# A change to a kernel

A Trainium2 kernel in Tile for eight cores. Each change is traced through the code before it is run; then its result is given, and at the end why.

## The inputs

From the reference program:

~~~python
D_MODEL = 1024
BATCH = 1
SEQ = 1024
DEPTH = 2
GRID_W = 64
CTX_LEN = 256
N_MIXERS = 4
ATT_HEADS = 8
ATT_DK = 64
ATT_DV = 2 * ATT_DK
ATT_QK_WIDTH = ATT_HEADS * 2 * ATT_DK
ATT_WIDTH = ATT_HEADS * ATT_DV
Q_BLOCK = 128
ROPE_BASE = 10000.0
CONF_WIDTH = D_MODEL
CONF_KW = 31
SC_WIDTH = D_MODEL
SC_KW = 3
POOL_WIDTH = D_MODEL
POOL_WINDOWS = (2, 4, 8, 16)
POOL_GROUP = POOL_WIDTH // len(POOL_WINDOWS)
DEEPNORM_ALPHA = (2 * DEPTH) ** 0.25
DEEPNORM_BETA = (8 * DEPTH) ** -0.25
LN_EPS = 1e-5
kernel_name = "hybrid_interleaved_diffusion_block"
_drawn_inputs = setup_float32
def setup_float32(seed: int = 0) -> dict:
    key = jax.random.key(0)
    ks = iter(jax.random.split(key, 64))
    nrm = lambda shape, s: jax.random.normal(next(ks), shape, jnp.float32) * s
    nA, nB, nC, nD = (_layers_of_kind(k) for k in range(N_MIXERS))
    D = D_MODEL
    return {
        "x": nrm((BATCH, SEQ, D), 1.0),
        "c": nrm((BATCH, D), 1.0),
        "ctx": nrm((BATCH, CTX_LEN, D), 1.0),
        "c_ctx": nrm((D,), 1.0),
        "mod_w": nrm((DEPTH, D, 3 * D), D ** -0.5),
        "mod_b": nrm((DEPTH, 3 * D), 0.02),
        "ln_g": 1.0 + nrm((DEPTH, D), 0.05),
        "ln_b": nrm((DEPTH, D), 0.02),
        "attn_w_in": nrm((nA, D, 2 * ATT_QK_WIDTH + 2 * ATT_WIDTH), D ** -0.5),
        "attn_w_out": nrm((nA, ATT_WIDTH, D), ATT_WIDTH ** -0.5 * DEEPNORM_BETA),
        "attn_lambda_q1": nrm((nA, ATT_DK), 0.1),
        "attn_lambda_k1": nrm((nA, ATT_DK), 0.1),
        "attn_lambda_q2": nrm((nA, ATT_DK), 0.1),
        "attn_lambda_k2": nrm((nA, ATT_DK), 0.1),
        "attn_subln_g": 1.0 + nrm((nA, ATT_DV), 0.05),
        "conf_w_in": nrm((nB, D, 3 * CONF_WIDTH), D ** -0.5),
        "conf_dw_w": nrm((nB, CONF_KW, CONF_WIDTH), CONF_KW ** -0.5),
        "conf_dw_b": nrm((nB, CONF_WIDTH), 0.02),
        "conf_ln_g": 1.0 + nrm((nB, CONF_WIDTH), 0.05),
        "conf_ln_b": nrm((nB, CONF_WIDTH), 0.02),
        "conf_w_out": nrm((nB, CONF_WIDTH, D), CONF_WIDTH ** -0.5 * DEEPNORM_BETA),
        "sc_w_in": nrm((nC, D, 4 * SC_WIDTH), D ** -0.5),
        "sc_conv_w": nrm((nC, SC_KW, SC_WIDTH), SC_KW ** -0.5),
        "sc_w_out": nrm((nC, SC_WIDTH, D), SC_WIDTH ** -0.5 * DEEPNORM_BETA),
        "pool_w_in": nrm((nD, D, 2 * POOL_WIDTH), D ** -0.5),
        "pool_w_group": nrm((nD, len(POOL_WINDOWS), POOL_GROUP, POOL_GROUP), POOL_GROUP ** -0.5),
        "pool_scale": 1.0 + nrm((nD, POOL_WIDTH), 0.1),
        "pool_w_out": nrm((nD, POOL_WIDTH, D), POOL_WIDTH ** -0.5 * DEEPNORM_BETA),
    }
def setup_float32(seed=0):
    import zlib
    import numpy as np
    out = dict(_drawn_inputs(seed))
    spreads = {}
    factors = {'mod_b': 5.643,
     'attn_lambda_q1': 200.0,
     'attn_lambda_q2': 45.952,
     'attn_lambda_k2': 23.464,
     'attn_subln_g': 8.0,
     'conf_dw_b': 8.0,
     'conf_ln_g': 8.0,
     'conf_ln_b': 29.984}
    for name, (base, spread) in spreads.items():
        noise = np.random.default_rng([zlib.crc32(name.encode()), seed]).standard_normal(out[name].shape)
        drawn = base * np.exp(spread * noise) if base else spread * noise
        out[name] = __import__('jax').numpy.asarray(drawn.astype(out[name].dtype))
    for name, factor in factors.items():
        out[name] = (out[name] * factor).astype(out[name].dtype)
    return out
def setup_inputs():
    return {k: jnp.asarray(v).astype(jnp.bfloat16) for k, v in setup_float32(0).items()}
~~~

## The kernel

This version passes the check below. Parts that the changes do not touch are left out, as marked.

~~~python
import math
import numpy as np
import ml_dtypes
import concourse.bass as bass
from concourse import mybir
from concourse.libnrt import logical_to_physical_core_id, get_dma_mask_from_physical
BF = mybir.dt.bfloat16
F32 = mybir.dt.float32
AF = mybir.ActivationFunctionType
OP = mybir.AluOpType
AX = mybir.AxisListType
G = [list(range(8))]
# ... lines 13 to 18 stand in the diff
        "ctx": (None, W8, None),
        "mod_w": (None, None, W8),
        "mod_b": (None, W8),
        "conf_dw_w": (None, None, W8),
        "conf_dw_b": (None, W8),
    }
def _consts():
    bf = ml_dtypes.bfloat16
# ... lines 27 to 31 left out
    cos = np.concatenate([np.cos(ang).T] * 2, 0)
    sin = np.concatenate([np.sin(ang).T] * 2, 0)
    rm = np.zeros((128, 128), np.float32)
# ... lines 35 to 47 left out
    cf = np.concatenate([np.eye(128), np.ones((128, 128))], 1).astype(np.float32)
    return cb, cf, cos.astype(bf), sin.astype(bf)
def kernel(tc, ins, outs):
    nc = tc.nc
    out = outs[0]
    pid = nc.partition_id()
    cbn, cfn, cosn, sinn = _consts()
    d_cb = nc.inline_tensor(cbn, "k_cb")
    d_cf = nc.inline_tensor(cfn, "k_cf")
    d_cos = nc.inline_tensor(cosn, "k_cos")
    d_sin = nc.inline_tensor(sinn, "k_sin")
    with tc.sbuf_pool(name="sb", bufs=1) as sb, tc.sbuf_pool(name="wk", bufs=2) as wk, \
            tc.psum_pool(name="ps", bufs=1) as pp, \
            tc.manual_schedule(engines={mybir.EngineType.PE, mybir.EngineType.DVE, mybir.EngineType.Activation}):
        def S(shape, dt, name, tag=None):
            return sb.tile(shape, dt, name=name, tag=tag or name)
        def big():
            return pp.tile([128, 1024], F32, name="big", tag="big", bufs=2)
        def av(name):
            return pp.tile([128, 512], F32, name=name, tag="av", bufs=3)
        pre = [True]
        def misc(shape, dt):
            if pre[0]:
                return pp.tile(shape, dt, name="avm", tag="av", bufs=3)
            return pp.tile(shape, dt, name="misc", tag="misc", bufs=1)
# ... lines 73 to 77 left out
        cf = S([128, 256], F32, "cf")
        warm = S([128, 512], BF, "warm")
# ... lines 80 to 91 left out
        def fill(n):
            fp_ = pp.tile([128, 512], F32, name="fill", tag="misc", bufs=1)
            for _ in range(n):
                nc.tensor.matmul(fp_[:], lhsT=warm[:, 0:128], rhs=warm[:], start=True, stop=True)
        fill(5)
        wi = ins["attn_w_in"][0].rearrange("(k p) n -> p k n", p=128)
        wvz = S([128, 8, 256], BF, "wvz")
        wa = [S([128, 8, 128], BF, f"wa{j}") for j in range(2)]
        ld(out=wa[0][:], in_=wi[:, :, bass.ds(pid * 128, 128)])
        ident = cb[:, 0:128]
        rm = cb[:, 128:256]
# ... lines 103 to 105 left out
        onesb = cb[:, 300:428]
        identf = cf[:, 0:128]
        onesf = cf[:, 128:256]
        mm = nc.tensor.matmul
        negh = S([128, 1], F32, "negh")
        nc.gpsimd.memset(negh[:], -0.5)
        def tr(o, i, idn):
            mm(o, lhsT=i, rhs=idn, start=True, stop=True, is_transpose=True)
# ... lines 114 to 130 left out
        xal = S([128, 4, 8, 2, 160], BF, "xal", "xal")
        xall = [xal[:, j] for j in range(4)]
        colev = []
# ... lines 134 to 148 left out
        mcr = [S([128, 24, 2], F32, f"modc{l}") for l in range(2)]
        with tc.collective(replica_groups=G, shared_outs=[xal[:], mcr[0][:]], sems=5) as cc:
            def agx(j):
                return cc.remote_dma_broadcast_einops(xall[j], xT[:, 2 * j:2 * j + 2, :], remote_sem=cc.sems[j],
                                                      repeat="R p k f -> S p R k f")
            n0 = agx(0)
            nr = cc.remote_dma_broadcast_einops(mcr[0][:].rearrange("p (r i) w -> p r (i w)", i=3), col0[:], remote_sem=cc.sems[4], repeat="R p f -> S p R f")
            cc.wait_inc(cc.sems[4], nr, acquire=[mcr[0][:]], block_collective=True)
            n1, n2, n3 = agx(1), agx(2), agx(3)
            fence0 = cc.wait_inc(cc.sems[0], n0, acquire=[xall[0]])
            cc.wait_inc(cc.sems[1], n1, acquire=[xall[1]])
            cc.wait_inc(cc.sems[2], n2, acquire=[xall[2]])
            fence1 = cc.wait_inc(cc.sems[3], n3, acquire=[xall[3]])
        def after(inst, fence):
            tc.add_manual_dep(inst.ins, fence.ins.name, mybir.DependencyInfo(mybir.DependencyClass.Sync, mybir.DependencyReason.DATA))
# ... lines 164 to 284 stand in the diff
            nc.vector.tensor_scalar_add(ve[:, 0:n], var, eps)
            nc.gpsimd.tensor_tensor(out=dst, in0=ve[:, 0:n], in1=negh[:].to_broadcast([128, n]), op=OP.pow)
        def prep_mod1():
            col1 = modcol(1, mw1)
# ... lines 289 to 319 stand in the diff
            nlam = S([128, 1], F32, "nlam")
            nc.vector.scalar_tensor_tensor(nlam[:], le[:, 1:2], -0.2, le[:, 0:1], op0=OP.add, op1=OP.subtract)
# ... lines 322 to 328 stand in the diff
            acol = S([128, 8], F32, "acol")
            bcol = S([128, 8], F32, "bcol")
            nc.vector.tensor_mul(acol[:], vcol[:, 16:24], mc1[:, 8:16, 0])
# ... lines 332 to 342 stand in the diff
            nc.vector.tensor_copy(wcol[:], wps[:])
            w4 = S([128, 32, 32], BF, "w4")
            nc.gpsimd.tensor_tensor(out=w4[:], in0=wcol[:].unsqueeze(2).to_broadcast([128, 32, 32]),
                                    in1=e4.unsqueeze(1).to_broadcast([128, 32, 32]), op=OP.mult)
            u4 = S([128, 4, 1056], BF, "u4", "mw")
            nc.gpsimd.memset(u4[:, :, 0:16], 0.0)
            nc.gpsimd.memset(u4[:, :, 1036:1056], 0.0)
            W["w4"], W["u4"] = w4, u4
        def gfold(l, key, ks):
# ... lines 352 to 469 stand in the diff
        fill(3)
        st0 = S([128, 2, 6], F32, "st0")
        for h in range(2):
            for k in range(8):
                mm(xps[h][:], lhsT=yA[:, k, :], rhs=wo[:, k, 512 * h:512 * h + 512], start=False, stop=(k == 7))
            nc.vector.bn_stats(st0[:, h, :], xps[h][:])
        fill(7)
        mv0 = S([128, 2], F32, "mv0")
        nc.vector.bn_aggr(mv0[:], st0[:])
# ... lines 479 to 492 left out
        for k in range(8):
            src = tps2[k % 2][:, 128 * (k // 2):128 * (k // 2) + 128]
# ... lines 495 to 502 left out
        nc.gpsimd.tensor_tensor(out=x1[:], in0=x1[:], in1=b0r[:], op=OP.add)
        uT = S([128, 8, 128], BF, "uT", "hx2")
        for j in range(2):
            ga = av("ga")
            gg = av("gg")
            for dst, base in ((gg, 1024), (ga, 0)):
                for i in range(4):
                    c0 = base + 128 * (4 * j + i)
                    for k in range(8):
                        mm(dst[:, 128 * i:128 * i + 128], lhsT=wc[k][:, c0:c0 + 128], rhs=h1[k][:], start=(k == 0), stop=(k == 7))
            th = wk.tile([128, 512], F32, name="thg", tag="th")
# ... lines 514 to 519 stand in the diff
                dst = u4[32 * s:32 * s + 32, :, 15 - s:15 - s + 1024].rearrange("c g (R f) -> c g R f", R=8)
                n += cc.remote_dma_broadcast_einops(dst, uT[:], remote_sem=cc.sems[0],
# ... lines 522 to 537 stand in the diff
            if h == 0:
                sq = S([128, 8, 128], BF, "sq", "hx6")
            for j in range(8):
                for g in range(4):
                    mm(cps[32 * g:32 * g + 32, :], lhsT=w4[:, 8 * g + j, :], rhs=u4[:, g, 512 * h + 4 * j:512 * h + 4 * j + 512],
                       start=(j == 0), stop=(j == 7), tile_position=(0, 32 * g), skip_group_check=True)
            hs = slice(4 * h, 4 * h + 4)
            nc.scalar.activation(cv[:, hs, :].rearrange("p a b -> p (a b)"), cps[:], AF.Identity, bias=vcol[:, 32:33])
            nc.vector.tensor_mul(sq[:, hs, :], cv[:, hs, :], cv[:, hs, :])
        fill(4)
        stp = misc([128, 8, 2], F32)
        for k in range(8):
            for a, src in enumerate((cv, sq)):
                mm(stp[:, k, a:a + 1], lhsT=src[:, k, :], rhs=onesb[:, 0:1], start=(k == 0 and a == 0), stop=True,
                   skip_group_check=True)
# ... lines 553 to 557 left out
        with tc.collective(replica_groups=G, shared_outs=[ct[:], sta[:]], sems=2) as cc:
            n = cc.remote_dma_broadcast_einops(ct[:], cv[:], remote_sem=cc.sems[0], rearrange="R p S f -> S p R f")
            n2 = cc.remote_dma_broadcast_einops(sta[:], stl[:], remote_sem=cc.sems[1], rearrange="R p S f -> S p R f")
            cc.wait_inc(cc.sems[1], n2, acquire=[sta[:]])
            cc.wait_inc(cc.sems[0], n, acquire=[ct[:]])
# ... lines 563 to 567 left out
        nc.vector.scalar_tensor_tensor(va[:], me[:, 1:2], 1.0 / 1024, nm2[:], op0=OP.mult, op1=OP.add)
        rst = S([128, 2], F32, "rst")
        rsqrt_(rst[:, 0:1], va[:], EPS)
        nc.vector.scalar_tensor_tensor(rst[:, 1:2], me[:, 0:1], -1.0 / 1024, rst[:, 0:1], op0=OP.mult, op1=OP.mult)
        bps = misc([128, 256], F32)
        for a in range(2):
            mm(bps[:, 128 * a:128 * a + 128], lhsT=rst[:, a:a + 1].to_broadcast([128, 128]), rhs=identf, start=(a == 0),
               stop=True, skip_group_check=True)
        bst = S([128, 2, 128], BF, "bst")
# ... lines 577 to 583 stand in the diff
        fill(6)
        for h in range(2):
            sl = slice(4 * h, 4 * h + 4)
            nc.vector.tensor_mul(n1[:, sl, :], ct[:, sl, :], bst[:, 0:1, :].to_broadcast([128, 4, 128]))
# ... lines 588 to 597 stand in the diff
                for k in kk:
                    mm(fps[h][:], lhsT=y2[:, k, :], rhs=wco[:, k, sl], start=False, stop=(k == 7))
        st1 = S([128, 2, 6], F32, "st1")
        for h in range(2):
            nc.vector.bn_stats(st1[:, h, :], fps[h][:])
        mv1 = S([128, 2], F32, "mv1")
        nc.vector.bn_aggr(mv1[:], st1[:])
        rst1 = S([128, 1], F32, "rst1")
        rsqrt_(rst1[:], mv1[:, 1:2], EPS / (ALPHA * ALPHA))
        xf = S([128, 1024], BF, "xf", "asb")
# ... lines 608 to 618 left out
        with tc.collective(replica_groups=G, shared_outs=[wo[:]], sems=NP) as cc:
            for arm in tc.SwitchCoreId([mybir.EngineType.Pool], n=128):
# ... lines 621 to 624 left out
                if me_ == 0:
                    cc.wait_entry_barrier(synchronizes=[wo[:]])
                    tot = sum(bin(get_dma_mask_from_physical(logical_to_physical_core_id(base + r), ph)).count("1")
                              for r in range(1, 8))
                    for i in range(NP):
                        cc.wait_inc(cc.sems[i], tot, acquire=[wo[:, :, CW * i:CW * i + CW]])
                else:
                    for i in range(NP):
                        cs = slice(CW * i, CW * i + CW)
                        cc.remote_dma(wo[:, me_, cs], xf[:, cs], remote_sem=cc.sems[i], pid=ph % 8,
# ... lines 635 to 639 left out
~~~

## The check

Each version is built for the chip and then run in the instruction-level simulator with its race detector on. The run must end, and the outputs must be finite and agree with the reference within bounds. A version can fail by a data race, a semaphore race, a deadlock, NaN or inf, wrong values, a read of memory that it has not written, or a refusal by the build. The simulator fills memory that was never written with NaN and refuses most reads of bytes that still belong to an earlier tile. Tile gives a tile its slot at its first write; tiles of one tag take their slots in the order in which the code first writes them, while other ready work may be reordered; a deadlock over slots is found when the kernel is built. The race detector takes semaphore waits and drains, with what follows from them, as order. Queue order serves between TensorE's matmuls and transposes, except in the row-tile case below; on another engine it does not order a compute instruction's write after an earlier compute instruction's read, whatever the distance. It also counts as data races, when nothing orders them, two engines on one PSUM bank and 32-partition quadrant, reads included; two matmuls from different row tiles of one tiling mode into one bank and quadrant; and two Pool instructions in which different Q7 cores both read or both write the same 16 partitions, the cores being counted from each operand's start partition. A wait on an engine's compute instruction covers its earlier compute instructions. Most reads of SBUF or PSUM bytes last written under another tensor's name are refused, padding included.

## Change 1, to the kernel above

~~~diff
--- before.py
+++ after.py
@@ -13,6 +13,8 @@
 W8 = ("core_a", "core_b", "hbm")
 ALPHA = math.sqrt(2.0)
 EPS = 1e-5
+LR_LO, LR_HI = math.exp(-60.0), math.exp(60.0)
+NSUM = 2048
 def input_shard_spec():
     return {
         "x": (None, W8, None),
@@ -164,121 +166,121 @@
         def ldl(fence, **kw):
             after(nc.sync.dma_start(**kw), fence)
         ldl(colev[0], out=wa[1][:], in_=wi[:, :, bass.ds(pid * 128 + 1024, 128)])
-        for j in (2, 3):
-            ldl(fence1, out=wvz[:, :, 128 * (j - 2):128 * (j - 2) + 128], in_=wi[:, :, bass.ds(pid * 128 + j * 1024, 128)])
-        mw1 = S([128, 8, 384], BF, "mw1", "mw")
-        ldl(fence1, out=mw1[:], in_=ins["mod_w"][1].rearrange("(k p) n -> p k n", p=128))
         cos = S([128, 1024], BF, "cos")
         sin = S([128, 1024], BF, "sin")
-        ldl(fence1, out=cos[:], in_=d_cos[:])
-        ldl(fence1, out=sin[:], in_=d_sin[:])
-        ldl(fence1, out=cf[:], in_=d_cf[:])
+        ldl(fence0, out=cos[:], in_=d_cos[:])
+        ldl(fence0, out=sin[:], in_=d_sin[:])
+        for j in (2, 3):
+            ldl(fence0, out=wvz[:, :, 128 * (j - 2):128 * (j - 2) + 128], in_=wi[:, :, bass.ds(pid * 128 + j * 1024, 128)])
+        mw1 = S([128, 8, 384], BF, "mw1", "mw")
+        ldl(fence0, out=mw1[:], in_=ins["mod_w"][1].rearrange("(k p) n -> p k n", p=128))
+        wo = S([128, 8, 1024], BF, "wo")
+        ldl(fence0, out=cf[:], in_=d_cf[:])
+        lq = S([64, 4], BF, "lq")
+        for j, n in enumerate(["attn_lambda_q1", "attn_lambda_k1", "attn_lambda_q2", "attn_lambda_k2"]):
+            ldl(fence0, out=lq[:, j:j + 1], in_=ins[n].rearrange("o p -> p o"))
+        sg = S([128, 128], BF, "sg")
+        ldl(fence0, out=sg[:], in_=ins["attn_subln_g"][0].partition_broadcast(128))
+        vrow = S([33, 128], BF, "vrow")
+        ldl(fence0, out=vrow[0:8, :], in_=ins["conf_ln_g"].rearrange("o (k p) -> (o k) p", p=128))
+        ldl(fence0, out=vrow[8:16, :], in_=ins["conf_ln_b"].rearrange("o (k p) -> (o k) p", p=128))
+        ldl(fence0, out=vrow[16:24, :], in_=ins["ln_g"][0:1].rearrange("o (k p) -> (o k) p", p=128))
+        ldl(fence0, out=vrow[24:32, :], in_=ins["ln_b"][0:1].rearrange("o (k p) -> (o k) p", p=128))
+        ldl(fence0, out=vrow[32:33, :], in_=ins["conf_dw_b"][:])
+        wcr = S([32, 128], BF, "wcr")
+        nc.vector.memset(wcr[:], 0.0)
+        ldl(fence0, out=wcr[0:31, :], in_=ins["conf_dw_w"][0])
+        ldl(fence0, out=wo[:], in_=ins["attn_w_out"][0].rearrange("(k p) n -> p k n", p=128))
+        W = {}
+        wc = []
+        rowb = []
         def modcols(l):
             sc = mcr[l]
             nc.vector.tensor_scalar_add(sc[:, 8:16, :], sc[:, 8:16, :], 1.0)
             return sc
-        def gate_fold(l, w, mc):
+        def misc1(shape, dt):
+            return pp.tile(shape, dt, name="misc", tag="misc", bufs=1)
+        def gate_diag(l, mc):
             gc = S([128, 8], F32, f"gatec{l}")
-            nc.vector.tensor_scalar_mul(gc[:], mc[:, 16:24, 0], (0.25 if l else 1.0) / ALPHA)
+            nc.vector.tensor_scalar_mul(gc[:], mc[:, 16:24, 0], 1.0 / ALPHA)
             gd = S([128, 8, 128], BF, f"gated{l}", "gated")
             for k in range(8):
                 nc.vector.tensor_scalar_mul(gd[:, k, :], ident, gc[:, k:k + 1])
-            gr = S([128, 1024], BF, f"gater{l}", "gater")
-            for h in range(2):
-                ps = misc([128, 512], F32)
-                mm(ps[:], lhsT=onesb, rhs=gd[:, 4 * h:4 * h + 4, :].rearrange("p a b -> p (a b)"), start=True, stop=True)
-                nc.vector.tensor_copy(gr[:, 512 * h:512 * h + 512], ps[:])
-            if w is None:
-                return gr
-            for k in range(8):
-                nc.vector.tensor_mul(w[:, k, :], w[:, k, :], gr[:])
+            W["gd", l] = gd
+            W["gr", l] = S([128, 1024], BF, f"gater{l}", "gater")
+        def gate_mm(l, h):
+            ps = misc1([128, 512], F32)
+            mm(ps[:], lhsT=onesb, rhs=W["gd", l][:, 4 * h:4 * h + 4, :].rearrange("p a b -> p (a b)"), start=True, stop=True)
+            W["gps", l, h] = ps
+        def gate_ev(l, h):
+            nc.vector.tensor_copy(W["gr", l][:, 512 * h:512 * h + 512], W["gps", l, h][:])
         mc0 = modcols(0)
         hx = [S([128, 1024], BF, f"hx{k}") for k in range(8)]
         hc = [S([128, 256], BF, f"hc{k}") for k in range(8)]
-        for k in range(8):
+        qT = S([128, 1024], BF, "qT")
+        kT = S([128, 1280], BF, "kT")
+        qk0 = [big(), big()]
+        qk1 = [av("qps1"), av("kps1")]
+        def mod_x(k):
             xa = xall[k // 2]
             nc.vector.tensor_scalar(hx[k][:].rearrange("p (r f) -> p r f", r=8), xa[:, :, k % 2, 0:128],
                                     mc0[:, 8 + k, 0:1], mc0[:, k, 0:1], op0=OP.mult, op1=OP.add)
             nc.scalar.activation(hc[k][:].rearrange("p (r f) -> p r f", r=8), xa[:, :, k % 2, 128:160], AF.Identity,
                                  scale=mc0[:, 8 + k, 1:2], bias=mc0[:, k, 1:2])
-        qps, kps, kcps = big(), big(), av("kcps")
-        for kk in (range(0, 2), range(2, 4), range(4, 6), range(6, 8)):
-            for ps, w in ((qps, wa[0]), (kps, wa[1])):
+        for j in range(4):
+            kk = (2 * j, 2 * j + 1)
+            for k in kk:
+                mod_x(k)
+            for dst, w, h in ((qk0[0], 0, 0), (qk0[1], 1, 0), (qk1[1], 1, 1), (qk1[0], 0, 1)):
                 for k in kk:
-                    for h in range(2):
-                        mm(ps[:, 512 * h:512 * h + 512], lhsT=w[:, k, :], rhs=hx[k][:, 512 * h:512 * h + 512],
-                           start=(k == 0), stop=(k == 7))
-            for k in kk:
-                mm(kcps[:, 0:256], lhsT=wa[1][:, k, :], rhs=hc[k][:], start=(k == 0), stop=(k == 7))
-        qz = [[S([128, 512], BF, f"q{m}{h}") for h in range(2)] for m in range(2)]
-        for h in range(2):
-            nc.gpsimd.memset(qz[0][h][64:128, :], 0.0)
-            nc.gpsimd.memset(qz[1][h][0:64, :], 0.0)
-        lq = S([64, 4], BF, "lq")
-        for j, n in enumerate(["attn_lambda_q1", "attn_lambda_k1", "attn_lambda_q2", "attn_lambda_k2"]):
-            ldl(fence1, out=lq[:, j:j + 1], in_=ins[n].rearrange("o p -> p o"))
-        sg = S([128, 128], BF, "sg")
-        ldl(fence1, out=sg[:], in_=ins["attn_subln_g"][0].partition_broadcast(128))
-        vrow = S([33, 128], BF, "vrow")
-        ldl(fence1, out=vrow[0:8, :], in_=ins["conf_ln_g"].rearrange("o (k p) -> (o k) p", p=128))
-        ldl(fence1, out=vrow[8:16, :], in_=ins["conf_ln_b"].rearrange("o (k p) -> (o k) p", p=128))
-        ldl(fence1, out=vrow[16:24, :], in_=ins["ln_g"][0:1].rearrange("o (k p) -> (o k) p", p=128))
-        ldl(fence1, out=vrow[24:32, :], in_=ins["ln_b"][0:1].rearrange("o (k p) -> (o k) p", p=128))
-        ldl(fence1, out=vrow[32:33, :], in_=ins["conf_dw_b"][:])
-        wcr = S([32, 128], BF, "wcr")
-        nc.vector.memset(wcr[:], 0.0)
-        ldl(fence1, out=wcr[0:31, :], in_=ins["conf_dw_w"][0])
-        wo = S([128, 8, 1024], BF, "wo")
-        ldl(fence1, out=wo[:], in_=ins["attn_w_out"][0].rearrange("(k p) n -> p k n", p=128))
-        rq_ps = {}
-        kTs = [S([128, 512], BF, "kT0"), S([128, 512], BF, "kT1"), S([128, 256], BF, "kTc")]
-        qbs = {}
-        def evac(which, h):
-            qb = wk.tile([128, 512], BF, name="qb", bufs=4)
-            nc.scalar.copy(qb[:], (qps if which == "q" else kps)[:, 512 * h:512 * h + 512])
-            qbs[which, h] = qb
-        def rope(which, h, ps):
+                    mm(dst[:, 0:512], lhsT=wa[w][:, k, :], rhs=hx[k][:, 512 * h:512 * h + 512], start=(k == 0), stop=(k == 7))
+            if j == 0:
+                gate_diag(0, mc0)
+                gate_mm(0, 0)
+            elif j == 1:
+                gate_ev(0, 0)
+                gate_mm(0, 1)
+            elif j == 2:
+                gate_ev(0, 1)
+        qb = {}
+        def evac(which, h, eng):
+            t = wk.tile([128, 512], BF, name="qb", bufs=4)
+            src = (qk0, qk1)[h][which]
+            (nc.scalar.copy if eng == "a" else nc.vector.tensor_copy)(t[:], src[:, 0:512])
+            t1 = wk.tile([128, 512], BF, name="t1", bufs=4)
+            nc.gpsimd.tensor_tensor(out=t1[:], in0=t[:], in1=cos[:, 512 * h:512 * h + 512], op=OP.mult)
+            qb[which, h] = t, t1
+        def rope_mm(which, h, ps):
+            mm(ps, lhsT=rm, rhs=qb[which, h][0][:], start=True, stop=True)
+            qb[which, h] += (ps,)
+        def rope(which, h):
+            _, t1, ps = qb[which, h]
             sl = slice(512 * h, 512 * h + 512)
-            qb = qbs[which, h]
-            mm(ps[:], lhsT=rm, rhs=qb[:], start=True, stop=True)
-            t1 = wk.tile([128, 512], BF, name="t1")
             t2 = wk.tile([128, 512], BF, name="t2")
-            nc.vector.tensor_mul(t1[:], qb[:], cos[:, sl])
-            nc.vector.tensor_mul(t2[:], ps[:], sin[:, sl])
-            if which == "q":
-                nc.vector.tensor_add(qz[0][h][0:64, :], t1[0:64, :], t2[0:64, :])
-                nc.vector.tensor_add(qz[1][h][64:128, :], t1[64:128, :], t2[64:128, :])
-            else:
-                nc.vector.tensor_add(kTs[h][:], t1[:], t2[:])
-        vts = [S([128, 2, 129], BF, f"vt{p}") for p in range(5)]
-        for p in range(5):
-            nc.gpsimd.memset(vts[p][:, :, 128:129], 1.0)
+            nc.vector.tensor_mul(t2[:], ps, sin[:, sl])
+            nc.vector.tensor_add((qT, kT)[which][:, sl], t1[:], t2[:])
+        vts = [S([128, 129], BF, f"vt{t}") for t in range(10)]
+        for t in range(10):
+            nc.gpsimd.memset(vts[t][:, 128:129], 1.0)
         gz = S([128, 8, 128], F32, "gz")
         sg4 = S([128, 128], F32, "sg4")
-        def vz(p, ps):
-            for i in range(2):
-                t = 2 * p + i
-                for k in range(8):
-                    mm(ps[:, 256 * i:256 * i + 256], lhsT=hx[k][:, 128 * t:128 * t + 128], rhs=wvz[:, k, :],
-                       start=(k == 0), stop=(k == 7))
-            pv = ps[:].rearrange("p (a b) -> p a b", a=2)
-            th = wk.tile([128, 2, 128], F32, name="th")
-            nc.scalar.activation(th[:], pv[:, :, 128:256], AF.Tanh, scale=0.5)
-            nc.vector.tensor_copy(vts[p][:, :, 0:128], pv[:, :, 0:128])
-            nc.vector.scalar_tensor_tensor(gz[:, 2 * p:2 * p + 2, :], th[:], 1.0, pv[:, :, 128:256],
-                                           op0=OP.add, op1=OP.mult)
-            nc.gpsimd.tensor_tensor(out=gz[:, 2 * p:2 * p + 2, :], in0=gz[:, 2 * p:2 * p + 2, :],
-                                    in1=sg4[:].unsqueeze(1).to_broadcast([128, 2, 128]), op=OP.mult)
+        def vz(t):
+            ps = misc1([128, 256], F32)
+            for k in range(8):
+                mm(ps[:], lhsT=hx[k][:, 128 * t:128 * t + 128], rhs=wvz[:, k, :], start=(k == 0), stop=(k == 7))
+            th = wk.tile([128, 128], F32, name="th")
+            nc.vector.tensor_copy(vts[t][:, 0:128], ps[:, 0:128])
+            nc.scalar.activation(th[:], ps[:, 128:256], AF.Tanh, scale=0.5)
+            nc.vector.scalar_tensor_tensor(gz[:, t, :], th[:], 1.0, ps[:, 128:256], op0=OP.add, op1=OP.mult)
+            nc.gpsimd.tensor_tensor(out=gz[:, t, :], in0=gz[:, t, :], in1=sg4[:], op=OP.mult)
         def vctx():
-            ps = misc([128, 512], F32)
+            ps = misc1([128, 256], F32)
             for i in range(2):
                 for k in range(8):
                     mm(ps[:, 128 * i:128 * i + 128], lhsT=hc[k][:, 128 * i:128 * i + 128], rhs=wvz[:, k, 0:128],
                        start=(k == 0), stop=(k == 7))
-            nc.vector.tensor_copy(vts[4][:, :, 0:128], ps[:, 0:256].rearrange("p (a b) -> p a b", a=2))
-        wc = []
-        rowb = []
-        W = {}
+            for i in range(2):
+                nc.vector.tensor_copy(vts[8 + i][:, 0:128], ps[:, 128 * i:128 * i + 128])
         def rsqrt_(dst, var, eps):
             n = dst.shape[1]
             ve = wk.tile([128, 4], F32, name="ve")
@@ -289,31 +291,21 @@
             with tc.collective(replica_groups=G, shared_outs=[mcr[1][:]], sems=1) as cc:
                 n = cc.remote_dma_broadcast_einops(mcr[1][:].rearrange("p (r i) w -> p r (i w)", i=3), col1[:],
                                                    remote_sem=cc.sems[0], repeat="R p f -> S p R f")
-                fence2 = cc.wait_inc(cc.sems[0], n, acquire=[mcr[1][:]])
-            wco = S([128, 8, 1024], BF, "wco", "xal")
-            ldl(fence2, out=wco[:], in_=ins["conf_w_out"][0].rearrange("(k p) n -> p k n", p=128))
-            W["wco"] = wco
+                cc.wait_inc(cc.sems[0], n, acquire=[mcr[1][:]])
             wci = ins["conf_w_in"][0].rearrange("(k p) n -> p k n", p=128)
             for k in range(8):
                 w = S([128, 3072], BF, f"wc{k}")
-                ldl(fence2, out=w[:], in_=wci[:, k, :])
+                ldl(colev[1], out=w[:], in_=wci[:, k, :])
                 wc.append(w)
             for nm in ("ln_g", "ln_b"):
                 t = S([128, 1024], BF, f"{nm}0")
-                ldl(fence2, out=t[:], in_=ins[nm][0].partition_broadcast(128))
+                ldl(colev[1], out=t[:], in_=ins[nm][0].partition_broadcast(128))
                 rowb.append(t)
-            W["fence2"] = fence2
-        evac("q", 0)
-        evac("k", 0)
-        evac("q", 1)
-        evac("k", 1)
-        nc.scalar.copy(kTs[2][:], kcps[:, 0:256])
-        nc.vector.tensor_scalar_mul(sg4[:], sg[:], 0.4)
         def prep_lambda():
             lpf = S([64, 2], F32, "lpf")
             nc.vector.tensor_mul(lpf[:, 0:1], lq[:, 0:1], lq[:, 1:2])
             nc.vector.tensor_mul(lpf[:, 1:2], lq[:, 2:3], lq[:, 3:4])
-            lps = misc([128, 2], F32)
+            lps = misc1([128, 2], F32)
             mm(lps[:], lhsT=onesf[0:64, :], rhs=lpf[:], start=True, stop=True)
             le = S([128, 2], F32, "le")
             nc.scalar.activation(le[:], lps[:], AF.Exp)
@@ -322,7 +314,7 @@
             W["nlam"] = nlam
         def prep_vec():
             mc1 = modcols(1)
-            vps = misc([128, 33], BF)
+            vps = misc1([128, 33], BF)
             tr(vps[:], vrow[:], cb[0:33, 0:33])
             vcol = S([128, 33], F32, "vcol")
             nc.vector.tensor_copy(vcol[:], vps[:])
@@ -332,11 +324,15 @@
             nc.vector.tensor_mul(bcol[:], vcol[:, 24:32], mc1[:, 8:16, 0])
             nc.vector.tensor_add(bcol[:], bcol[:], mc1[:, 0:8, 0])
             W["mc1"], W["vcol"], W["acol"], W["bcol"] = mc1, vcol, acol, bcol
+            gate_diag(1, mc1)
         def prep_conv():
             wrep = S([32, 4, 4, 32], BF, "wrep")
             nc.gpsimd.tensor_tensor(out=wrep[:], in0=wcr[:].rearrange("p (g c) -> p g c", g=4).unsqueeze(2).to_broadcast([32, 4, 4, 32]),
                                     in1=msk.unsqueeze(1).unsqueeze(3).to_broadcast([32, 4, 4, 32]), op=OP.mult)
-            wps = misc([128, 32], F32)
+            W["wrep"] = wrep
+        def prep_conv2():
+            wrep = W["wrep"]
+            wps = misc1([128, 32], F32)
             for g in range(4):
                 mm(wps[:, 8 * g:8 * g + 8], lhsT=wrep[:, g].rearrange("p s c -> p (s c)"), rhs=sel, start=True, stop=True)
             wcol = S([128, 32], BF, "wcol")
@@ -352,118 +348,215 @@
             def f():
                 w = wo if l == 0 else W["wco"]
                 for k in ks:
-                    nc.vector.tensor_mul(w[:, k, :], w[:, k, :], W[key][:])
+                    nc.vector.tensor_mul(w[:, k, :], w[:, k, :], W["gr", l][:])
             return f
-        def post0():
+        evac(0, 0, "a")
+        evac(1, 0, "d")
+        evac(1, 1, "a")
+        evac(0, 1, "a")
+        rope_mm(0, 0, qk0[0][:, 512:1024])
+        rope_mm(1, 0, qk0[1][:, 512:1024])
+        rope(0, 0)
+        rope(1, 0)
+        kcps = misc1([128, 256], F32)
+        for k in range(8):
+            mm(kcps[:], lhsT=wa[1][:, k, :], rhs=hc[k][:], start=(k == 0), stop=(k == 7))
+        nc.scalar.copy(kT[:, 1024:1280], kcps[:])
+        rope_mm(1, 1, av("rk1")[:])
+        rope_mm(0, 1, av("rq1")[:])
+        nc.gpsimd.tensor_scalar_mul(sg4[:], sg[:], 0.4)
+        vz(0)
+        pre[0] = False
+        yT = S([128, 8, 128], BF, "yT")
+        lrs = S([128, 16], F32, "lrs")
+        og = S([128, 8, 128], BF, "og")
+        rs = S([128, 8], F32, "rs")
+        pts = {}
+        accs = {}
+        def score(s):
+            qh, kt = s // 10, s % 10
+            sp = big()
+            ks = slice(128 * kt, 128 * kt + 128)
+            for m in range(2):
+                hp = slice(64 * m, 64 * m + 64)
+                mm(sp[:, 512 * m:512 * m + 512], lhsT=kT[hp, ks], rhs=qT[hp, 512 * qh:512 * qh + 512], start=True, stop=True)
+            p = wk.tile([128, 1024], BF, name="pexp", bufs=4)
+            nc.scalar.activation(p[:], sp[:], AF.Exp, scale=0.125)
+            pts[s] = p
+        def slot(b, i):
+            return b[i // 3][:, 129 * (i % 3):129 * (i % 3) + 129]
+        def attend(s):
+            qh, kt = s // 10, s % 10
+            if kt == 0:
+                accs[qh] = [av(f"acc{b}") for b in range(3)]
+            p = pts[s]
+            for i in range(8):
+                c0 = 512 * (i % 2) + 128 * (i // 2)
+                mm(slot(accs[qh], i), lhsT=p[:, c0:c0 + 128], rhs=vts[kt][:], start=(kt == 0 and i % 3 == 0),
+                   stop=(kt == 9), skip_group_check=True)
+        def NB(b):
+            return 3 if b < 2 else 2
+        def view(acc, b):
+            return acc[b][:, 0:129 * NB(b)].rearrange("p (a c) -> p a c", c=129)
+        def rows(qh, src):
+            lr = lrs[:, 8 * qh:8 * qh + 8]
+            for b in range(3):
+                nc.vector.reciprocal(lr[:, 3 * b:3 * b + NB(b)], src(b)[:, :, 128])
+            lm = S([128, 4], F32, f"lm{qh}")
+            nc.vector.tensor_scalar_mul(lm[:], lr.rearrange("p (a b) -> p a b", b=2)[:, :, 1], W["nlam"][:])
+            return lr, lm
+        def diag_t(qh, ptiles, copies):
+            dg = wk.tile([128, 4, 128], BF, name="dg", bufs=1)
+            for i in range(4):
+                nc.vector.tensor_scalar_mul(dg[:, i, :], ident, rs[:, 4 * qh + i:4 * qh + i + 1])
+                t = ptiles[i // 2]
+                mm(t[:, 128 * (i % 2):128 * (i % 2) + 128], lhsT=og[:, 4 * qh + i, :], rhs=dg[:, i, :], start=True, stop=True)
+            for j in range(2):
+                copies[j](yT[:, 4 * qh + 2 * j:4 * qh + 2 * j + 2, :].rearrange("p a b -> p (a b)"), ptiles[j])
+        def evac0():
+            asb = S([128, 9, 129], F32, "asb")
+            for b in range(3):
+                nc.vector.tensor_copy(asb[:, 3 * b:3 * b + NB(b), :], view(accs[0], b))
+            W["asb"] = asb
+        def post0a():
+            asb = W["asb"]
+            lr, lm = rows(0, lambda b: asb[:, 3 * b:3 * b + NB(b), :])
+            W["o0"] = S([128, 4, 128], F32, "o0")
+            for i in range(4):
+                t0 = wk.tile([128, 128], F32, name="t0", bufs=4)
+                nc.gpsimd.tensor_scalar_mul(t0[:], asb[:, 2 * i, 0:128], lr[:, 2 * i:2 * i + 1])
+                nc.vector.scalar_tensor_tensor(W["o0"][:, i, :], asb[:, 2 * i + 1, 0:128], lm[:, i:i + 1], t0[:],
+                                               op0=OP.mult, op1=OP.add)
+        def post0b():
+            ss = S([128, 4], F32, "ss0")
+            for i in range(4):
+                o = W["o0"][:, i, :]
+                jk = wk.tile([128, 128], F32, name="jk")
+                nc.vector.scalar_tensor_tensor(jk[:], o, 1.0 / 128, o, op0=OP.mult, op1=OP.mult, accum_out=ss[:, i:i + 1])
+                nc.gpsimd.tensor_tensor(out=og[:, i, :], in0=o, in1=gz[:, i, :], op=OP.mult)
+            rsqrt_(rs[:, 0:4], ss[:], EPS)
+        def post0c():
+            pt = misc1([128, 512], F32)
+            diag_t(0, (pt[:, 0:256], pt[:, 256:512]), (nc.vector.tensor_copy, nc.vector.tensor_copy))
+        def safe_attention():
+            qz = S([128, 2, 128], BF, "qz", "jk0")
+            nc.vector.memset(qz[:], 0.0)
+            with tc.For_i(0, 8) as qt:
+                for m in range(2):
+                    hp = slice(64 * m, 64 * m + 64)
+                    nc.vector.tensor_copy(qz[hp, m, :], qT[hp, bass.ds(qt * 128, 128)])
+                ls = wk.tile([128, 4], F32, name="ls")
+                mx = wk.tile([128, 4], F32, name="mxs")
+                acc = av("sacc")
+                for m in range(2):
+                    sa, sc = big(), big()
+                    q = qz[:, m, :]
+                    mm(sa[:, 0:512], lhsT=q, rhs=kT[:, 0:512], start=True, stop=True)
+                    mm(sa[:, 512:1024], lhsT=q, rhs=kT[:, 512:1024], start=True, stop=True)
+                    mm(sc[:, 0:256], lhsT=q, rhs=kT[:, 1024:1280], start=True, stop=True)
+                    nc.vector.tensor_reduce(mx[:, 0:1], sa[:], axis=AX.X, op=OP.max)
+                    nc.vector.tensor_reduce(mx[:, 1:2], sc[:, 0:256], axis=AX.X, op=OP.max)
+                    nc.vector.tensor_tensor(out=mx[:, 2:3], in0=mx[:, 0:1], in1=mx[:, 1:2], op=OP.max)
+                    nc.vector.tensor_scalar_mul(mx[:, 3:4], mx[:, 2:3], -0.125)
+                    pa = wk.tile([128, 1024], BF, name="pa", tag="pexp", bufs=4)
+                    pb = wk.tile([128, 1024], BF, name="pb", tag="pexp", bufs=4)
+                    nc.scalar.activation(pa[:], sa[:], AF.Exp, scale=0.125, bias=mx[:, 3:4])
+                    nc.scalar.activation(pb[:, 0:256], sc[:, 0:256], AF.Exp, scale=0.125, bias=mx[:, 3:4])
+                    for k2 in range(5):
+                        tpp = misc([128, 2, 128], BF)
+                        for i in range(2):
+                            kt = 2 * k2 + i
+                            tr(tpp[:, i, :], pa[:, 128 * kt:128 * kt + 128] if kt < 8 else pb[:, 128 * (kt - 8):128 * (kt - 8) + 128], ident)
+                        pT = wk.tile([128, 2, 128], BF, name="pT", tag="t1", bufs=4)
+                        nc.vector.tensor_copy(pT[:], tpp[:])
+                        for i in range(2):
+                            mm(acc[:, 256 * m:256 * m + 129], lhsT=pT[:, i, :], rhs=vts[2 * k2 + i][:],
+                               start=(k2 == 0 and i == 0), stop=(k2 == 4 and i == 1))
+                    nc.vector.reciprocal(ls[:, m:m + 1], acc[:, 256 * m + 128:256 * m + 129])
+                nc.vector.tensor_mul(ls[:, 2:3], ls[:, 1:2], W["nlam"][:])
+                t0 = wk.tile([128, 128], F32, name="st0", tag="t0", bufs=4)
+                nc.vector.tensor_scalar_mul(t0[:], acc[:, 0:128], ls[:, 0:1])
+                oo = wk.tile([128, 128], F32, name="so", tag="t0", bufs=4)
+                nc.vector.scalar_tensor_tensor(oo[:], acc[:, 256:384], ls[:, 2:3], t0[:], op0=OP.mult, op1=OP.add)
+                jk = wk.tile([128, 128], F32, name="sjk", tag="jk")
+                nc.vector.scalar_tensor_tensor(jk[:], oo[:], 1.0 / 128, oo[:], op0=OP.mult, op1=OP.mult, accum_out=ls[:, 3:4])
+                rr = wk.tile([128, 4], F32, name="srs")
+                rsqrt_(rr[:, 0:1], ls[:, 3:4], EPS)
+                nc.vector.scalar_tensor_tensor(og[:, bass.ds(qt, 1), :].rearrange("p a b -> p (a b)"), oo[:], rr[:, 0:1],
+                                               gz[:, bass.ds(qt, 1), :].rearrange("p a b -> p (a b)"), op0=OP.mult, op1=OP.mult)
+            nc.vector.memset(rs[:], 1.0)
             tp = misc([128, 4, 128], BF)
             for i in range(4):
-                tr(tp[:, i, :], ys[i][:], ident)
+                tr(tp[:, i, :], og[:, i, :], ident)
             nc.vector.tensor_copy(yT[:, 0:4, :], tp[:])
-        ys = [S([128, 128], BF, f"ys{i}") for i in range(4)]
-        vz(0, av("vz"))
-        rope("q", 0, av("rq"))
-        rope("k", 0, av("rq"))
-        vz(1, av("vz"))
-        prep_mod1()
-        rope("k", 1, av("rq"))
-        vz(2, av("vz"))
-        rope("q", 1, av("rq"))
-        prep_lambda()
-        prep_conv()
-        vz(3, av("vz"))
-        W["gr0"] = gate_fold(0, None, mc0)
-        vctx()
-        pre[0] = False
-        hooks = {(0, 3): gfold(0, "gr0", (0,)), (0, 4): gfold(0, "gr0", (1,)), (0, 5): gfold(0, "gr0", (2,)),
-                 (0, 6): gfold(0, "gr0", (3,)), (0, 7): prep_vec, (0, 8): gfold(0, "gr0", (4,)),
-                 (1, 1): gfold(0, "gr0", (5,)), (1, 3): post0, (1, 4): gfold(0, "gr0", (6, 7)),
-                 (1, 5): lambda: W.update(gr1=gate_fold(1, None, W["mc1"])),
-                 (1, 6): gfold(1, "gr1", (0,)), (1, 7): gfold(1, "gr1", (1,)), (1, 8): gfold(1, "gr1", (2,))}
-        yT = S([128, 8, 128], BF, "yT")
-        for qh in range(2):
-            qs = slice(512 * qh, 512 * qh + 512)
-            accs = [av(f"acc{b}") for b in range(3)]
-            def slot(i):
-                return accs[i // 3][:, 129 * (i % 3):129 * (i % 3) + 129]
-            pts = {}
-            def score(kt):
-                sp = big()
-                ks = slice(128 * (kt % 4), 128 * (kt % 4) + 128)
-                kt_ = kTs[kt // 4]
-                mm(sp[:, 0:512], lhsT=kt_[:, ks], rhs=qz[0][qh][:], start=True, stop=True)
-                mm(sp[:, 512:1024], lhsT=kt_[:, ks], rhs=qz[1][qh][:], start=True, stop=True)
-                p = wk.tile([128, 1024], BF, name="pexp", bufs=4)
-                nc.scalar.activation(p[:], sp[:], AF.Exp, scale=0.125)
-                pts[kt] = p
-            score(0)
-            for kt in range(10):
-                if kt < 9:
-                    score(kt + 1)
-                if (qh, kt) in hooks:
-                    hooks[qh, kt]()
-                p = pts[kt]
-                for i in range(8):
-                    mm(slot(i), lhsT=p[:, 512 * (i % 2) + 128 * (i // 2):512 * (i % 2) + 128 * (i // 2) + 128],
-                       rhs=vts[kt // 2][:, kt % 2, :], start=(kt == 0 and i % 3 == 0), stop=(kt == 9), skip_group_check=True)
-            if qh == 0:
-                asb = S([128, 9, 129], F32, "asb")
-                for b in range(3):
-                    nb = 3 if b < 2 else 2
-                    (nc.scalar.copy if b == 1 else nc.vector.tensor_copy)(
-                        asb[:, 3 * b:3 * b + nb, :], accs[b][:, 0:129 * nb].rearrange("p (a c) -> p a c", c=129))
-                def slot(i):
-                    return asb[:, i, :]
-            lr = S([128, 8], F32, f"lr{qh}")
-            for b in range(3):
-                nb = 3 if b < 2 else 2
-                src = asb[:, 3 * b:3 * b + nb, :] if qh == 0 else accs[b][:, 0:129 * nb].rearrange("p (a c) -> p a c", c=129)
-                nc.vector.reciprocal(lr[:, 3 * b:3 * b + nb], src[:, :, 128])
-            lm = S([128, 4], F32, f"lm{qh}")
-            nc.vector.tensor_scalar_mul(lm[:], lr[:].rearrange("p (a b) -> p a b", b=2)[:, :, 1], W["nlam"][:])
-            o = S([128, 4, 128], F32, f"o{qh}")
-            ss = S([128, 4], F32, f"ss{qh}")
-            rs = S([128, 4], F32, f"rs{qh}")
-            t0s = []
-            for i in range(4):
-                t0 = wk.tile([128, 128], F32, name="t0", bufs=4)
-                if qh == 0:
-                    nc.vector.tensor_scalar_mul(t0[:], slot(2 * i)[:, 0:128], lr[:, 2 * i:2 * i + 1])
-                else:
-                    nc.scalar.activation(t0[:], slot(2 * i)[:, 0:128], AF.Copy, scale=lr[:, 2 * i:2 * i + 1])
-                t0s.append(t0)
-            if qh == 1:
-                fill(12)
-            for pr in range(2):
-                for i in (2 * pr, 2 * pr + 1):
-                    nc.vector.scalar_tensor_tensor(o[:, i, :], slot(2 * i + 1)[:, 0:128], lm[:, i:i + 1], t0s[i][:],
-                                                   op0=OP.mult, op1=OP.add)
-                for i in (2 * pr, 2 * pr + 1):
-                    jk = wk.tile([128, 128], F32, name="jk")
-                    nc.vector.scalar_tensor_tensor(jk[:], o[:, i, :], 1.0 / 128, o[:, i, :], op0=OP.mult, op1=OP.mult,
-                                                   accum_out=ss[:, i:i + 1])
-                rsqrt_(rs[:, 2 * pr:2 * pr + 2], ss[:, 2 * pr:2 * pr + 2], EPS)
-            if qh == 0:
-                for i in range(4):
-                    nc.vector.scalar_tensor_tensor(ys[i][:], o[:, i, :], rs[:, i:i + 1], gz[:, i, :], op0=OP.mult, op1=OP.mult)
+        hooks = {0: [lambda: vz(1), lambda: rope(1, 1), lambda: rope(0, 1)], 1: [lambda: vz(2)], 2: [lambda: vz(3)],
+                 3: [lambda: vz(4), prep_mod1], 4: [lambda: vz(5)], 5: [lambda: vz(6)], 6: [lambda: vz(7)], 7: [vctx],
+                 8: [prep_lambda, prep_conv, gfold(0, 0, (0,))], 9: [gfold(0, 0, (1,)), prep_conv2],
+                 11: [post0a], 12: [post0b], 13: [gfold(0, 0, (2, 3))], 14: [post0c], 15: [gfold(0, 0, (4, 5))],
+                 16: [gfold(0, 0, (6,))], 17: [gfold(0, 0, (7,))], 18: [prep_vec]}
+        score(0)
+        score(1)
+        for s in range(20):
+            if s < 18:
+                score(s + 2)
+            for f in hooks.get(s, ()):
+                f()
+            attend(s)
+            if s == 9:
+                evac0()
+        lr, lm = rows(1, lambda b: view(accs[1], b))
+        inr = S([128, 16], F32, "inr")
+        nc.vector.tensor_scalar(inr[:], lrs[:], LR_HI, None, op0=OP.is_lt)
+        cnt = S([128, 1], F32, "cnt")
+        nc.vector.scalar_tensor_tensor(inr[:], lrs[:], LR_LO, inr[:], op0=OP.is_gt, op1=OP.mult, accum_out=cnt[:])
+        fps_ = misc([1, 1], F32)
+        mm(fps_[:], lhsT=cnt[:], rhs=onesf[:, 0:1], start=True, stop=True)
+        o1 = S([128, 4, 128], F32, "o1")
+        ss1 = S([128, 4], F32, "ss1")
+        for i in range(4):
+            t0 = wk.tile([128, 128], F32, name="t0", bufs=4)
+            nc.scalar.activation(t0[:], slot(accs[1], 2 * i)[:, 0:128], AF.Copy, scale=lr[:, 2 * i:2 * i + 1])
+            nc.vector.scalar_tensor_tensor(o1[:, i, :], slot(accs[1], 2 * i + 1)[:, 0:128], lm[:, i:i + 1], t0[:],
+                                           op0=OP.mult, op1=OP.add)
+        flag = S([1, 1], mybir.dt.int32, "flag")
+        nc.scalar.copy(flag[:], fps_[:])
+        for i in range(4):
+            o = o1[:, i, :]
+            jk = wk.tile([128, 128], F32, name="jk")
+            if i < 2:
+                nc.scalar.activation(jk[:], o, AF.Square, scale=1.0 / math.sqrt(128.0), accum_out=ss1[:, i:i + 1])
             else:
-                tp = misc([128, 4, 128], BF)
-                for i in range(4):
-                    y = wk.tile([128, 128], BF, name="y")
-                    nc.vector.scalar_tensor_tensor(y[:], o[:, i, :], rs[:, i:i + 1], gz[:, 4 + i, :], op0=OP.mult, op1=OP.mult)
-                    tr(tp[:, i, :], y[:], ident)
-                nc.vector.tensor_copy(yT[:, 4:8, :], tp[:])
+                nc.vector.scalar_tensor_tensor(jk[:], o, 1.0 / 128, o, op0=OP.mult, op1=OP.mult, accum_out=ss1[:, i:i + 1])
+        for i in range(4):
+            e = nc.gpsimd if i < 3 else nc.vector
+            if i == 3:
+                rsqrt_(rs[:, 4:8], ss1[:], EPS)
+            e.tensor_tensor(out=og[:, 4 + i, :], in0=o1[:, i, :], in1=gz[:, 4 + i, :], op=OP.mult)
+        fill(10)
+        fv = nc.values_load(flag[0:1, 0:1], min_val=0, max_val=NSUM)
+        with tc.If(fv < NSUM):
+            safe_attention()
+        wact2 = S([1, 1], F32, "wact2")
+        nc.scalar.activation(wact2[:], warm[0:1, 0:1], AF.Silu)
+        pt1 = [big(), big()]
+        diag_t(1, [t[:, 0:256] for t in pt1], (nc.vector.tensor_copy, nc.scalar.copy))
         yA = S([128, 8, 128], BF, "yA", "xT")
         with tc.collective(replica_groups=G, shared_outs=[yA[:]], sems=1) as cc:
             n = cc.remote_dma_broadcast_einops(yA[:], yT[:], remote_sem=cc.sems[0], rearrange="R p S f -> S p R f")
             fence3 = cc.wait_inc(cc.sems[0], n, acquire=[yA[:]])
         vcol, acol, bcol, w4, u4 = W["vcol"], W["acol"], W["bcol"], W["w4"], W["u4"]
         g0r, b0r = rowb
+        wco = S([128, 8, 1024], BF, "wco", "xal")
+        ldl(fence3, out=wco[:], in_=ins["conf_w_out"][0].rearrange("(k p) n -> p k n", p=128))
+        W["wco"] = wco
         g1r = S([128, 1024], BF, "ln_g1", "cos")
         b1r = S([128, 1024], BF, "ln_b1", "sin")
         ldl(fence3, out=g1r[:], in_=ins["ln_g"][1].partition_broadcast(128))
         ldl(fence3, out=b1r[:], in_=ins["ln_b"][1].partition_broadcast(128))
-        wco = W["wco"]
-        gfold(1, "gr1", (3, 4, 5, 6, 7))()
+        gate_mm(1, 0)
+        gate_ev(1, 0)
+        gate_mm(1, 1)
+        gate_ev(1, 1)
         xps = [av("xp0"), av("xp1")]
         for h in range(2):
             mm(xps[h][:], lhsT=ident, rhs=xo[:, 512 * h:512 * h + 512], start=True, stop=False)
@@ -514,6 +607,8 @@
             nc.scalar.activation(th[:], gg[:], AF.Tanh, scale=0.5)
             nc.vector.scalar_tensor_tensor(uT[:, 4 * j:4 * j + 4, :].rearrange("p a b -> p (a b)"), th[:], 1.0, ga[:],
                                            op0=OP.add, op1=OP.mult)
+            if j == 0:
+                gfold(1, 1, range(4))()
         with tc.collective(replica_groups=G, shared_outs=[u4[:]], sems=1) as cc:
             n = 0
             for s in range(4):
@@ -522,16 +617,14 @@
                                                     rearrange="R (g c) S f -> S c g R f", sizes={"g": 4})
             cc.wait_inc(cc.sems[0], n, acquire=[u4[:]])
         zs = S([128, 8, 128], BF, "zs", "hx3")
+        gfold(1, 1, range(4, 8))()
         for j in range(2):
             gg = av("zz")
             for i in range(4):
                 c0 = 2048 + 128 * (4 * j + i)
                 for k in range(8):
                     mm(gg[:, 128 * i:128 * i + 128], lhsT=wc[k][:, c0:c0 + 128], rhs=h1[k][:], start=(k == 0), stop=(k == 7))
-            th = wk.tile([128, 512], F32, name="thz", tag="th")
-            nc.scalar.activation(th[:], gg[:], AF.Tanh, scale=0.5)
-            nc.vector.scalar_tensor_tensor(zs[:, 4 * j:4 * j + 4, :].rearrange("p a b -> p (a b)"), th[:], 1.0, gg[:],
-                                           op0=OP.add, op1=OP.mult)
+            nc.scalar.activation(zs[:, 4 * j:4 * j + 4, :].rearrange("p a b -> p (a b)"), gg[:], AF.Silu)
         cv = S([128, 8, 128], BF, "cv", "hx4")
         for h in range(2):
             cps = av("conv")
@@ -577,7 +670,7 @@
         nc.vector.tensor_copy(bst[:].rearrange("p a b -> p (a b)"), bps[:])
         y2 = S([128, 8, 128], BF, "y2", "hx7")
         n1 = S([128, 8, 128], BF, "n1", "wvz")
-        thv = S([128, 8, 128], F32, "thv", "gz")
+        thv = S([128, 8, 128], BF, "thv", "gz")
         fps = [av("fp0"), av("fp1")]
         for h in range(2):
             mm(fps[h][:], lhsT=ident, rhs=x1[:, 512 * h:512 * h + 512], start=True, stop=False)
@@ -588,10 +681,10 @@
             nc.vector.tensor_add(n1[:, sl, :], n1[:, sl, :], bst[:, 1:2, :].to_broadcast([128, 4, 128]))
             for k in range(4 * h, 4 * h + 4):
                 nc.vector.tensor_scalar(n1[:, k, :], n1[:, k, :], vcol[:, k:k + 1], vcol[:, 8 + k:9 + k], op0=OP.mult, op1=OP.add)
-            nc.scalar.activation(thv[:, sl, :], n1[:, sl, :], AF.Tanh, scale=0.5)
-            t3 = wk.tile([128, 4, 128], BF, name="t3")
-            nc.vector.tensor_mul(t3[:], n1[:, sl, :], zs[:, sl, :])
-            nc.vector.scalar_tensor_tensor(y2[:, sl, :], thv[:, sl, :], 1.0, t3[:], op0=OP.add, op1=OP.mult)
+            nc.scalar.activation(thv[:, sl, :], n1[:, sl, :], AF.Silu)
+        for h in range(2):
+            sl = slice(4 * h, 4 * h + 4)
+            nc.vector.tensor_mul(y2[:, sl, :], thv[:, sl, :], zs[:, sl, :])
         for kk in (range(4), range(4, 8)):
             for h in range(2):
                 sl = slice(512 * h, 512 * h + 512)
~~~

### Trace

1. The diff, hunk by hunk.
- Constants: LR_LO, LR_HI, NSUM = 2048.
- Loads move from fence1 to fence0, with cos and sin first. `gate_fold` becomes `gate_diag`, `gate_mm` and `gate_ev`. q/k go to `qT` [128,1024] and `kT` [128,1280]; projections use two `big` and two `av` tiles. `vts` becomes ten tiles, and `vz` handles one token tile in `misc`.
- `prep_mod1`: wc loads hang on `colev[1]`; the wco load leaves.
- `prep_vec` gains `gate_diag(1, mc1)`; `prep_conv` is split.
- Attention: 20 pipelined steps with K=64 score matmuls, diagonal-matmul normalisation, a range count and a conditional `safe_attention`. wco is loaded at fence3.
- The last hunks: Silu replaces tanh pairs, and the wco fold moves.

2. PSUM totals: big 2 x 2 banks, av 3, misc 1, which is 8. Projection: `(qk0[0], 0, 0), (qk0[1], 1, 0), (qk1[1], 1, 1), (qk1[0], 0, 1)` gives each group its own bank, with start at k=0 and stop at k=7. No group's start clears another's bits. `gate_mm(0,0)` sits in misc; `gate_ev(0,0)` is traced before `gate_mm(0,1)`, so the single slot turns over without a cycle.

3. Do `rk1` and `rq1` deadlock on av? kps1 and qps1 hold two slots and rk1 takes the third. rq1 needs a slot freed by `evac(1,1,"a")`, traced earlier on ACT with nothing behind rq1 in front of it. `rope(1,1)` and `rope(0,1)` in `hooks[0]` come before `attend(0)`, whose three accs need all three slots. Closed by `for f in hooks.get(s, ()): f()` preceding `attend(s)`.

4. `rope_mm(0, 0, qk0[0][:, 512:1024])` writes the second bank while ACT reads the first: different banks. `score(0)` takes that big slot after `rope(0,0)` on DVE has read it. ACT runs three of the four evacuations, the kc copy, vz(0)'s tanh, then exp(0).

5. Are kT and qT written before they are read? score(0) to score(3) read kT[:,0:512], from `rope(1,0)`. score(4) is traced at s=2, after hook 0 wrote kT[:,512:1024]. kt=8 and 9 read 1024:1280, from `nc.scalar.copy(kT[:, 1024:1280], kcps[:])`. score(10), traced at s=8, reads qT's second half, also from hook 0. vz(t) sits at hook t-1 and vctx at hook 7, so `vts[kt]` is filled before attend(kt), column 128 by its memset.

6. Do the half-array scores collide? m=0 uses partitions 0:64 and m=1 uses 64:128, two row tiles of one mode. The Trainium skill's PSUM page forbids two row tiles in one bank and quadrant. Output `sp[:, 512 * m:512 * m + 512]` puts m=0 in bank 0 and m=1 in bank 1 of the slot, and reuse of the slot keeps that assignment, with an exp in between. The other printed K<=64 matmuls (lambda at 0:64, the 33-row transpose, wrep) start at partition 0 and write misc. Operand partitions of lhsT and rhs agree. Closed; the row position comes from the operands' start.

7. Pipeline slots: exp(s+2) writes pexp slot (s+2)%4, last used by s-2, already attended. sp(s+2) follows exp(s). At s=9 attend(9) ends and `evac0` copies the accs; attend(10) writes new accs after it. At s=19 no score is traced. asb rows 0 to 7 are written and rows 0 to 7 read; row 8 is never read. `lrs[:, 0:8]` is written at s=11 and 8:16 at the end, before `inr` reads all 16.

8. misc through the hooks: vz's tile is read by DVE copy, ACT tanh and DVE STT in one bank; Tile's same-bank tracking serialises two engines on one tensor. Each later misc tile has its readers traced before the next misc writer: vctx, lps, wps, post0c, vps, fps_, fill(10). `prep_mod1` now runs with pre False, so a `misc` in `modcol` would use the misc tag. `modcol`'s body is left out; an explicit `av` there would meet the accs, but nothing printed shows one.

9. Is `mw` reused too soon? u4's memset is at s=9, after modcol's read of mw1 at s=3. `W["gr", 1]` shares "gater", but its first write is `gate_ev(1,0)`, after gfold(0) for k=7 at s=17. `gd` 1 is written at s=18, after both gate_mm(0). wco takes xal's slot after mod_x, and is loaded before gfold(1). All eight k are folded: range(4) at j=0 and range(4,8) after u4. The fps matmuls that read wco come later.

10. Arithmetic. (tanh+1)x is 2 silu(x); two such factors gave 4, cancelled by 0.25. Silu twice with 1/ALPHA agrees. uT keeps its factor, unchanged. The diagonal step computes og.T @ diag(rs), shape d by tokens, the layout the old transpose gave. og = o·gz unnormalised in bf16 keeps a wide exponent range, and rs in bf16 costs a rounding near 2^-9. The squares of o existed before; `AF.Square` with scale 1/sqrt(128) gives the same sum.

11. The count: lrs in (e^-60, e^60) marks 1.0; accum gives up to 16 per partition, the ones matmul 2048. `flag` is int32 from ACT, 2048 exactly, and `fv < NSUM` is false on ordinary data. cnt, fps_ and flag are written before their readers. If the branch is taken, `rs` becomes 1.0 and og holds normalised rows, so diag_t(1) still yields the right tiles; yT[:,0:4] is rewritten.

12. Must the branch build? sacc's groups at columns 0:129 and 256:385 share a bank; m=0 is finished when m=1 starts, and its data survive since start clears bits only. qz is zeroed, then filled by halves; each half matches its own quadrants. tpp is a bf16 transpose with unit step and even runs. Before the branch all accs, fill and score tiles have had their readers, so av, big and misc slots can be released. Control flow beside a manual schedule is not ruled out by anything printed.

13. Pool: all new Pool operands start at partition 0, so core assignments match; none is in PSUM (asb, o0, o1, gz, sg are SBUF). `post0a`'s t0 has 4 buffers. DVE two-input instructions start in one quadrant. Pool row scalars such as `lr` are [P,1].

14. SBUF: added qT 2 KB, kT 2.5 KB, og 2 KB, dg 1 KB, two more t1 2 KB, qz 0.5 KB. Removed: old q tiles 4 KB, kTs 2.5 KB, ys 1 KB, t3 2 KB, y 0.5 KB. These cancel to small tiles; the total cannot be formed.

15. Collectives: the mod1 exchange sends before its wait on every core, so the later Pool and DVE waits have no cross-core cycle. `colev[1]` is used after `modcol(1, mw1)`; its append is in left-out lines. yA's collective is unchanged.

16. Weighing: no printed line gives a fault. The riskiest new access is the pair of row-tiled score matmuls, closed by `sp[:, 512 * m:512 * m + 512]`. What remains is the build of the conditional and loop, and modcol's unseen PSUM tag. The forecast is a pass.

Verdict before the run: it passes the check (chance of passing: 75 in 100).

### Result

The version passed the check.

## Why change 1 passed

A near version deadlocked:

~~~text
concourse.bass_interp.DeadlockException: Deadlock detected!
Tile u4_756 (needed by I-757, InstMemset from kernel.py::344) is waiting for a slot of tag 'mw' of pool 'sb' (bufs=1); all of that tag's slots are held by mw1_233.
Tile acc2_456 (needed by I-463, InstMatmult from kernel.py::395) is waiting for a slot of tag 'av' of pool 'ps' (bufs=3); all of that tag's slots are held by acc0_454, acc1_455, rq1_401.
If the tiles on a line above must be live at the same time, raise bufs= for their tag or give some of them another tag.
Core 0, ins I-464, InstMatmult from kernel.py::395 deadlocked waiting for instruction I-463, InstMatmult from kernel.py::395 to start in instruction I-464
[cut]
~~~

From that version to this one:

~~~diff
--- before.py
+++ after.py
@@ -490,5 +490,5 @@
                 tr(tp[:, i, :], og[:, i, :], ident)
             nc.vector.tensor_copy(yT[:, 0:4, :], tp[:])
-        hooks = {0: [lambda: vz(1), lambda: rope(1, 1)], 1: [lambda: vz(2), lambda: rope(0, 1)], 2: [lambda: vz(3)],
+        hooks = {0: [lambda: vz(1), lambda: rope(1, 1), lambda: rope(0, 1)], 1: [lambda: vz(2)], 2: [lambda: vz(3)],
                  3: [lambda: vz(4), prep_mod1], 4: [lambda: vz(5)], 5: [lambda: vz(6)], 6: [lambda: vz(7)], 7: [vctx],
                  8: [prep_lambda, prep_conv, gfold(0, 0, (0,))], 9: [gfold(0, 0, (1,)), prep_conv2],
~~~

The tightest place is tag `av` of pool `ps`, with `bufs=3`. `rk1` and `rq1` hold two of its slots, and `attend(0)` needs all three at once: `accs[qh] = [av(f"acc{b}") for b in range(3)]`. The last reader of `rq1` is the `tensor_mul` in `rope(0, 1)`. This version traces it in `hooks[0]`, and `for f in hooks.get(s, ()): f()` stands before `attend(s)`. On DVE that read waits for nothing later than `vz(1)`, whose matmuls precede `attend(0)` on PE.

The near version put `rope(0, 1)` in hook 1, behind `vz(2)`. Its message names the result: `acc2_456` waits while `acc0_454`, `acc1_455` and `rq1_401` hold all three slots. PE, DVE and Activation are under `tc.manual_schedule`, so the cycle runs thus: I-463 in `attend(0)` needs the `rq1` slot; that read stands on DVE behind the copy in `vz(2)`; that copy needs matmuls behind I-463 on PE. The message names the slots; this path through DVE is read from the code. The `u4_756` line is likely a consequence: `prep_mod1`, in hook 3, comes after the blocked step.

The deciding rule is in the code and the message: a tile's last read must not depend on work behind the instruction that needs its slot.

On a chip. No chip run of this version is shown, and a pass in the simulator leaves that open.

The trace in hindsight. The forecast was right. Step 3 decided it: it counted the three `av` slots, asked about `rk1` and `rq1`, and closed on both ropes standing in `hooks[0]`, ahead of `attend(0)`. The near version keeps the loop over the hooks before `attend(s)` but moves `rope(0, 1)` out of `hooks[0]`.

No step's conclusion is false here. Two reasons are worded wrongly: in step 4, `rope_mm(0, 0, ...)` reads the output of `evac(0, 0, "a")`, so it follows ACT's read of the first bank and does not run during it; in step 12, the fill tiles have no readers at all.

Steps 8, 9 and 15 rested on the left-out body of `modcol` and the append to `colev`. The pass settles, in the simulator, that these and the SBUF total of step 14 build, and that the conditional of step 12 builds beside the manual schedule. Whether any run entered `safe_attention` is not shown, so the pass does not vouch for the values of that branch.

To carry over. When a hook list under a manual schedule moves a PSUM tile's last reader, count the tag's slots at the next step that needs them all, and check that this read precedes it without depending on matmuls queued behind it.
